# Memory cross-attention phase rewritten as an unrolled software pipeline that stores its output already transposed, with the heads phase reduced to the differential branch

A Trainium2 kernel in raw Bass, reviewed for correctness before it was run.

## The reference

~~~python
import math
import jax, jax.numpy as jnp
from jax import lax
import numpy as np
D_MODEL = 1024
BATCH = 1
SEQ = 512
DEPTH = 1
DEC_BATCH = 1
DEC_SEQ = 2048
PAST_LEN = 128
N_MEM = 256
BRANCH_W = 512
N_BRANCH = 3
EPS = 1e-6
GLA_HEADS = 4
GLA_DK = 64
GLA_DV = 128
GLA_RANK = 16
GLA_TAU = 16.0
GLA_CHUNK = 64
GLA_Q = GLA_HEADS * GLA_DK
GLA_V = GLA_HEADS * GLA_DV
DIFF_HEADS = 4
DIFF_HD = 64
DIFF_DV = 2 * DIFF_HD
DIFF_QK = DIFF_HEADS * 2 * DIFF_HD
DIFF_V = DIFF_HEADS * DIFF_DV
Q_BLOCK = 128
CROSS_HEADS = 4
CROSS_HD = 128
CROSS_Q = CROSS_HEADS * CROSS_HD
SPLITS = (GLA_Q, GLA_Q, GLA_V, 2 * GLA_RANK, BRANCH_W,
          DIFF_QK, DIFF_QK, DIFF_V, BRANCH_W,
          CROSS_Q, BRANCH_W, N_BRANCH * D_MODEL)
IN_COLS = GLA_Q * 2 + GLA_V + 2 * GLA_RANK + BRANCH_W + DIFF_QK * 2 + DIFF_V + BRANCH_W + CROSS_Q + BRANCH_W + N_BRANCH * D_MODEL
kernel_name = "hybrid_gla_diffattn_memxattn_encoder"
def rmsnorm(x, g):
    xf = x.astype(jnp.float32)
    y = xf * lax.rsqrt(jnp.mean(xf * xf, axis=-1, keepdims=True) + EPS)
    return (y * g.astype(jnp.float32)).astype(x.dtype)
def gla_scan(q, k, v, log_a):
    B, H, T, DK = q.shape
    DV = v.shape[-1]
    n = T // GLA_CHUNK
    def to_chunks(a):
        return jnp.moveaxis(a.reshape(B, H, n, GLA_CHUNK, a.shape[-1]), 2, 0)
    mask = jnp.tril(jnp.ones((GLA_CHUNK, GLA_CHUNK), dtype=bool))[:, :, None]
    def step(S, inp):
        qc, kc, vc, ac = inp
        b = jnp.cumsum(ac, axis=2)
        o_inter = jnp.einsum('bhtd,bhdv->bhtv', qc * jnp.exp(b), S)
        diff = b[:, :, :, None, :] - b[:, :, None, :, :]
        decay = jnp.exp(jnp.where(mask, diff, -jnp.inf))
        att = jnp.einsum('bhtd,bhsd,bhtsd->bhts', qc, kc, decay)
        o = o_inter + jnp.einsum('bhts,bhsv->bhtv', att, vc)
        b_last = b[:, :, -1:, :]
        S = jnp.exp(b_last[:, :, 0, :])[..., None] * S + jnp.einsum(
            'bhsd,bhsv->bhdv', kc * jnp.exp(b_last - b), vc)
        return S, o
    S0 = jnp.zeros((B, H, DK, DV), jnp.float32)
    _, o = lax.scan(step, S0, (to_chunks(q), to_chunks(k), to_chunks(v), to_chunks(log_a)))
    return jnp.moveaxis(o, 0, 2).reshape(B, H, T, DV)
def gla_branch(q, k, v, glr, w2, b2, g_norm):
    B, T, _ = q.shape
    def heads(a, d):
        return a.reshape(B, T, GLA_HEADS, d).transpose(0, 2, 1, 3).astype(jnp.float32)
    qh = heads(q, GLA_DK) * (GLA_DK ** -0.5)
    kh = heads(k, GLA_DK)
    vh = heads(v, GLA_DV)
    glr = glr.astype(jnp.float32).reshape(B, T, 2, GLA_RANK)
    gate_logits = jnp.einsum('btir,irk->btik', glr, w2.astype(jnp.float32)) + b2.astype(jnp.float32)
    log_a = jax.nn.log_sigmoid(gate_logits) / GLA_TAU
    la_f = heads(log_a[:, :, 0], GLA_DK)
    la_b = heads(log_a[:, :, 1], GLA_DK)
    flip = lambda a: jnp.flip(a, axis=2)
    o_f = gla_scan(qh, kh, vh, la_f)
    o_b = flip(gla_scan(flip(qh), flip(kh), flip(vh), flip(la_b)))
    o = rmsnorm(o_f + o_b, g_norm)
    return o.transpose(0, 2, 1, 3).reshape(B, T, GLA_V)
def diff_attention(q, k, v, lam_params, g_norm, lambda_init):
    B, T, _ = q.shape
    H, HD = DIFF_HEADS, DIFF_HD
    qh = q.reshape(B, T, H, 2, HD).transpose(3, 0, 2, 1, 4).astype(jnp.float32) * (HD ** -0.5)
    kh = k.reshape(B, T, H, 2, HD).transpose(3, 0, 2, 1, 4).astype(jnp.float32)
    vh = v.reshape(B, T, H, DIFF_DV).transpose(0, 2, 1, 3).astype(jnp.float32)
    lp = lam_params.astype(jnp.float32)
    lam = jnp.exp(jnp.sum(lp[0] * lp[1])) - jnp.exp(jnp.sum(lp[2] * lp[3])) + lambda_init
    slopes = 2.0 ** (-8.0 * (jnp.arange(H, dtype=jnp.float32) + 1.0) / H)
    pos = jnp.arange(T, dtype=jnp.float32)
    nb = T // Q_BLOCK
    qb = qh.reshape(2, B, H, nb, Q_BLOCK, HD).transpose(3, 0, 1, 2, 4, 5)
    starts = jnp.arange(nb, dtype=jnp.int32) * Q_BLOCK
    def block(inp):
        qblk, t0 = inp
        tq = t0.astype(jnp.float32) + jnp.arange(Q_BLOCK, dtype=jnp.float32)
        bias = -slopes[:, None, None] * jnp.abs(tq[:, None] - pos[None, :])
        s = jnp.einsum('ibhqd,ibhkd->ibhqk', qblk, kh) + bias
        p = jax.nn.softmax(s, axis=-1)
        a = p[0] - lam * p[1]
        return jnp.einsum('bhqk,bhkv->bhqv', a, vh)
    o = lax.map(block, (qb, starts))
    o = o.transpose(1, 2, 0, 3, 4).reshape(B, H, T, DIFF_DV)
    o = rmsnorm(o, g_norm) * (1.0 - lambda_init)
    return o.transpose(0, 2, 1, 3).reshape(B, T, DIFF_V)
def memory_cross_attention(q, mem, mem_norm_g, w_kv):
    B, T, _ = q.shape
    M = mem.shape[1]
    m = rmsnorm(mem, mem_norm_g)
    kv = jnp.einsum('bmd,de->bme', m, w_kv)
    kh = kv[..., :CROSS_Q].reshape(B, M, CROSS_HEADS, CROSS_HD).astype(jnp.float32)
    vh = kv[..., CROSS_Q:].reshape(B, M, CROSS_HEADS, CROSS_HD).astype(jnp.float32)
    qh = q.reshape(B, T, CROSS_HEADS, CROSS_HD).astype(jnp.float32) * (CROSS_HD ** -0.5)
    p = jax.nn.softmax(jnp.einsum('bthd,bmhd->bhtm', qh, kh), axis=-1)
    o = jnp.einsum('bhtm,bmhd->bthd', p, vh)
    return o.reshape(B, T, CROSS_Q)
def trunk(x, mem, norm_g, w_in, gla_gate_w2, gla_gate_b, gla_norm_g, diff_lambda,
          diff_norm_g, mem_norm_g, w_mem_kv, w_branch, w_out, final_norm_g):
    B, T, D = x.shape
    offsets = [int(o) for o in np.cumsum(np.array(SPLITS))[:-1]]
    for l in range(DEPTH):
        lambda_init = 0.8 - 0.6 * math.exp(-0.3 * l)
        h = rmsnorm(x, norm_g[l])
        proj = jnp.einsum('btd,de->bte', h, w_in[l])
        (g_q, g_k, g_v, g_lr, z_a, d_q, d_k, d_v, z_b, c_q, z_c, gate_in) = jnp.split(proj, offsets, axis=-1)
        o_a = gla_branch(g_q, g_k, g_v, g_lr, gla_gate_w2[l], gla_gate_b[l], gla_norm_g[l]).astype(x.dtype) * jax.nn.silu(z_a)
        o_b = diff_attention(d_q, d_k, d_v, diff_lambda[l], diff_norm_g[l], lambda_init).astype(x.dtype) * jax.nn.silu(z_b)
        o_c = memory_cross_attention(c_q, mem, mem_norm_g[l], w_mem_kv[l]).astype(x.dtype) * jax.nn.silu(z_c)
        branches = jnp.stack([o_a, o_b, o_c], axis=2)
        gates = jax.nn.sigmoid(gate_in.reshape(B, T, N_BRANCH, D))
        merged = jnp.sum(gates * jnp.einsum('btiw,iwd->btid', branches, w_branch[l]), axis=2)
        x = x + jnp.einsum('btd,de->bte', merged, w_out[l])
    return rmsnorm(x, final_norm_g)
def setup_inputs(seed: int = 0) -> dict:
    key = jax.random.key(seed)
    ks = jax.random.split(key, 17)
    f32 = jnp.float32
    nrm = lambda k, s: jax.random.normal(k, s, f32)
    return {
        "x_prompt": nrm(ks[0], (BATCH, SEQ, D_MODEL)),
        "x_sample": nrm(ks[1], (DEC_BATCH, DEC_SEQ, D_MODEL)),
        "mem_prompt": nrm(ks[2], (BATCH, N_MEM, D_MODEL)),
        "mem_sample": nrm(ks[3], (DEC_BATCH, N_MEM, D_MODEL)),
        "norm_g": 1.0 + 0.02 * nrm(ks[4], (DEPTH, D_MODEL)),
        "w_in": nrm(ks[5], (DEPTH, D_MODEL, IN_COLS)) * D_MODEL ** -0.5,
        "gla_gate_w2": nrm(ks[6], (DEPTH, 2, GLA_RANK, GLA_Q)) * GLA_RANK ** -0.5,
        "gla_gate_b": 0.1 * nrm(ks[7], (DEPTH, 2, GLA_Q)),
        "gla_norm_g": 1.0 + 0.02 * nrm(ks[8], (DEPTH, GLA_DV)),
        "diff_lambda": 0.1 * nrm(ks[9], (DEPTH, 4, DIFF_HD)),
        "diff_norm_g": 1.0 + 0.02 * nrm(ks[10], (DEPTH, DIFF_DV)),
        "mem_norm_g": 1.0 + 0.02 * nrm(ks[11], (DEPTH, D_MODEL)),
        "w_mem_kv": nrm(ks[12], (DEPTH, D_MODEL, 2 * CROSS_Q)) * D_MODEL ** -0.5,
        "w_branch": nrm(ks[13], (DEPTH, N_BRANCH, BRANCH_W, D_MODEL)) * BRANCH_W ** -0.5,
        "w_out": nrm(ks[14], (DEPTH, D_MODEL, D_MODEL)) * D_MODEL ** -0.5,
        "final_norm_g": 1.0 + 0.02 * nrm(ks[15], (D_MODEL,)),
    }
def reference(x_prompt, x_sample, mem_prompt, mem_sample, norm_g, w_in, gla_gate_w2, gla_gate_b,
              gla_norm_g, diff_lambda, diff_norm_g, mem_norm_g, w_mem_kv, w_branch, w_out, final_norm_g):
    y_prompt = trunk(x_prompt, mem_prompt, norm_g, w_in, gla_gate_w2, gla_gate_b, gla_norm_g, diff_lambda,
                     diff_norm_g, mem_norm_g, w_mem_kv, w_branch, w_out, final_norm_g)
    y_sample = trunk(x_sample, mem_sample, norm_g, w_in, gla_gate_w2, gla_gate_b, gla_norm_g, diff_lambda,
                     diff_norm_g, mem_norm_g, w_mem_kv, w_branch, w_out, final_norm_g)
    return (y_prompt, y_sample)
_drawn_inputs = setup_inputs
def setup_inputs(seed=0):
    import zlib
    import numpy as np
    out = dict(_drawn_inputs(seed))
    spreads = {}
    factors = {'norm_g': 3.57,
     'gla_gate_b': 4.502,
     'gla_norm_g': 8.0,
     'diff_lambda': 8.0,
     'diff_norm_g': 8.0,
     'mem_norm_g': 8.0,
     'final_norm_g': 2.859}
    for name, (base, spread) in spreads.items():
        noise = np.random.default_rng([zlib.crc32(name.encode()), seed]).standard_normal(out[name].shape)
        drawn = base * np.exp(spread * noise) if base else spread * noise
        out[name] = __import__('jax').numpy.asarray(drawn.astype(out[name].dtype))
    for name, factor in factors.items():
        out[name] = (out[name] * factor).astype(out[name].dtype)
    return out
~~~

## The kernel before

This version passed the check below.

Parts that the change does not touch are left out, as marked.

~~~python
import concourse.bass as bass
from concourse import mybir
from contextlib import ExitStack
import numpy as np
FP32 = mybir.dt.float32
FP32R = mybir.dt.float32r
I32 = mybir.dt.int32
ALU = mybir.AluOpType
ACT = mybir.ActivationFunctionType
AXX = mybir.AxisListType.X
P = 128
D = 1024
KT = D // P
SEQS = (512, 2048)
TOK = sum(SEQS)
N_MEM = 256
MEM = 2 * N_MEM
ROWS = TOK + MEM
CH = 512
EPS = 1e-6
LAMBDA_INIT = 0.2
H = 4
GK = 64
GV = 128
RANK = 16
TAU = 16.0
W = 512
N_FEAT = 16
GQ_BLOCK, GK_BLOCK, DQ_BLOCK, DK_BLOCK, CQ_BLOCK = 0, 2, 4, 8, 12
SLOPES = [2.0 ** (-8.0 * (h + 1) / H) for h in range(H)]
ALIBI_MID = max(SEQS) - P
ALIBI_W = ALIBI_MID + max(SEQS)
LEVELS = (64, 32, 16, 8, 4, 2, 1)
class Mem:
# ... lines 35 to 37 left out
    def sb(self, name, shape, dtype=FP32):
        return self.ctx.enter_context(self.nc.sbuf_tensor(f"{self.phase}_{name}", shape, dtype))
    def ps(self, name, shape):
        return self.ctx.enter_context(self.nc.psum_tensor(f"{self.phase}_{name}", shape, FP32))
    def sem(self, name):
        s = self.nc.alloc_semaphore(f"{self.phase}_{name}")
# ... lines 44 to 64 left out
RSQRT_STEPS = 11
# ... lines 66 to 76 left out
def phase_norm(nc, x_all, gains, ident_dram, hT_hi, hT_lo):
    with ExitStack() as ctx:
        m = Mem(nc, ctx, "norm")
        B = 2
# ... lines 81 to 102 left out
        PER = RSQRT_STEPS + 1
# ... lines 104 to 160 left out
def phase_project(nc, name, hT_hi, hT_lo, first_token, n_chunks, w_stream, n_stream, w_narrow, w_values, featT, narrowT, values):
    with ExitStack() as ctx:
        m = Mem(nc, ctx, name)
        NV, NN = len(w_values), len(w_narrow)
        SLOTS, BANKS, TT, COLS = 2, 4, CH // P, W // P
# ... lines 166 to 290 left out
def phase_decay(nc, narrowT, w2, L_hi, L_lo):
    with ExitStack() as ctx:
        m = Mem(nc, ctx, "decay")
        B, N2 = 4, 2 * H * GK
        K = 2 * RANK + 1
# ... lines 296 to 357 left out
N_TYPES = len(LEVELS) + 2
LAST, INTER = 0, N_TYPES - 1
# ... lines 360 to 380 left out
def phase_gla_forward(nc, featT, L_hi_dram, L_lo_dram, v_dram, sums_dram, picked_dram, diag_dram, ident_dram,
                      o_dram, qb_dram, kb_dram, decb_dram):
    with ExitStack() as ctx:
        m = Mem(nc, ctx, "glaf")
        S, PAIRS, NL = 2, H // 2, len(LEVELS)
        GROUP = 3
        LG = 4
# ... lines 388 to 395 left out
        X = m.sb("X", [P, 2, PAIRS, N_TYPES, P])
        Q = m.sb("Q", [P, 2, PAIRS, N_TYPES - 1, P])
        K = m.sb("K", [P, 2, PAIRS, N_TYPES - 1, P])
# ... lines 399 to 429 left out
        Z, NGR = 2 * PAIRS, -(-NL // LG)
        PG, PK = 1 + 2 * NGR, 1 + 2 * NL
        TILES = [(0, SEQS[0] // P), (SEQS[0] // P, TOK // P)]
# ... lines 433 to 585 left out
def phase_gla_backward(nc, v_dram, o_dram, qb_dram, kb_dram, decb_dram, gain_dram, ident_dram, oT):
    with ExitStack() as ctx:
        m = Mem(nc, ctx, "glab")
        S, PAIRS = 2, H // 2
# ... lines 590 to 618 left out
        STEPS = 4 + RSQRT_STEPS
        GROUPS = [(0, SEQS[0] // P, 0), (SEQS[0] // P, TOK // P, SEQS[0])]
# ... lines 621 to 707 left out
def phase_diff(nc, name, featT, v_dram, first, T, alibi_dram, slopes_dram, lambda_dram, ident_dram, o_dram):
    with ExitStack() as ctx:
        m = Mem(nc, ctx, name)
        S, HD, G, LAG = 2, 64, 4, 5
        nq, half = T // P, min(T, 1024)
        halves, KU = T // half, T // P // G
        SH = 2 * halves
        HB = 2 * G // nq if nq < 2 * G else 1
        U, BODIES = HB * nq, H // HB
# ... lines 717 to 734 left out
        MAX, NEG_MAX, SUM, RATIO = 0, 4, 6, 8
# ... lines 736 to 832 left out
        def _(pool):
# ... lines 834 to 844 left out
            def turn(u, has_scores):
# ... lines 846 to 852 left out
                pool.tensor_tensor(a[:, u.old_group, u.old, far], p[:, u.old_slot, 1, far], p[:, u.old_slot, 0, far], ALU.add).then_inc(far_combined, 1)
                pool.wait_ge(far_combined, u.n + (1 + COMBINED0))
                pool.sem_inc(pool_passed, 1)
            turns(pool, turn)
        @block.tensor
        def _(pe):
# ... lines 859 to 863 left out
            pe.matmul(oT_ps[:, :], ident[:, :], a[:, 0, 0, 0:G * P], start=True, stop=False)
            def scores(u, b):
                i, cols = keys(b)
                if b == 0:
# ... lines 868 to 871 left out
                for c in range(half // 512):
                    for n, part in enumerate((k_hi, k_lo)):
                        done = pe.matmul(s_ps[:, b % 2, c * 512:(c + 1) * 512], q[:, u.slot, i],
                                         part[:, i, cols.start + c * 512:cols.start + (c + 1) * 512], start=n == 0, stop=n == 1)
                done.then_inc(scores_done, 1)
            def transposes(u, c):
                if c == 0:
# ... lines 879 to 882 left out
                for j in range(G):
                    done = pe.transpose(t_ps[:, slot(u, c), j * P:(j + 1) * P], a[:, u.group, j, kt * P:(kt + 1) * P], ident[:, :])
                done.then_inc(turned, 1)
            def values(u, c):
                if c == 0:
                    pe.wait_ge(v_ready, u.v_splits)
# ... lines 889 to 893 left out
            def turn_back(u):
                pe.wait_ge(outT_ready, u.out + 1)
                pe.wait_ge(scaled, u.out)
                for j in range(G):
                    done = pe.transpose(o_ps[:, j], outT[:, j * P:(j + 1) * P], ident[:, :])
# ... lines 899 to 918 left out
        def _(act):
            act.preload_act_table(ACT.Exp)
            act.wait_ge(lam_steps, 2)
            act.activation(lam[:, 2:4], lam[:, 0:2], ACT.Exp).then_inc(lam_exp, 1)
            act.wait_ge(v_in, 16)
            act.activation(v_hi[:, :, :], v_raw[:, :, :], ACT.Copy).then_inc(v_hi_ready, 1)
            act.wait_ge(cleared, 3)
            act.wait_ge(consts_in, 64)
            def high(u, c):
                act.wait_ge(turned, u.s + (c + 1 + TURNED0))
                act.wait_ge(turn_used, u.s + (c - 1 + USED0))
                act.activation(aT_hi[:, slot(u, c)], t_ps[:, slot(u, c)], ACT.Copy).then_inc(hi_ready, 1)
            def exponentials(u, b):
                i, cols = keys(b)
                s, h = (u.old_slot, u.old_h) if i else (u.slot, u.h)
                act.wait_ge(max_ready, u.n * 2 + (1 - i))
                act.sem_inc(act_passed, 1)
                act.activation(p[:, s, i, cols], p[:, s, i, cols], ACT.Exp, bias=stat[:, s, NEG_MAX + i:NEG_MAX + i + 1],
                               scale=one(slopes, h + 1)[:, 1:2], accum_out=parts[:, s, i, b % halves:b % halves + 1]).then_inc(p_ready, 1)
            def queries_of(n, h, b, turn, scores):
                act.wait_ge(q_in[b], turn * 32 + 32)
                act.wait_ge(scores_done, scores)
                act.sem_inc(act_passed, 1)
                act.activation(q[:, b], q_raw[:, b], ACT.Identity, scale=one(slopes, h + 1)[:, 0:1]).then_inc(q_scaled, 1)
                act.wait_ge(q_scaled, n * 2 + 1)
                act.sem_inc(act_passed, 1)
                act.activation(q_raw[:, b], q_raw[:, b], ACT.Identity, scale=one(slopes, h + 1)[:, 0:1]).then_inc(q_scaled, 1)
            def scale_far(u):
                act.wait_ge(ratio_steps, u.n * 3 + 3)
                act.activation(p[:, u.old_slot, 1, far], p[:, u.old_slot, 1, far], ACT.Identity,
                               scale=stat[:, u.old_slot, RATIO:RATIO + 1]).then_inc(far_scaled, 1)
            def take_output(u):
                act.wait_ge(turn_used, u.s + USED0)
                act.wait_ge(turned_back, u.out)
                act.activation(outT[:, :], oT_ps[:, :], ACT.Copy).then_inc(outT_ready, 1)
                act.wait_ge(scaled, u.out)
                act.activation(inverse_out[:, :], inverse[:, u.out_slot, :, 0], ACT.Copy).then_inc(inverse_taken, 1)
            def scale_output(u):
                act.wait_ge(turned_back, u.out + 1)
                act.wait_ge(inverse_taken, u.out + 1)
                act.wait_ge(stored[u.out_slot], u.out_turn * 16)
                for j in range(G):
                    done = act.activation(o[:, u.out_slot, j], o_ps[:, j], ACT.Identity, scale=inverse_out[:, j:j + 1])
                done.then_inc(scaled, 1)
                act.wait_ge(scaled, u.out + 1)
                act.dma_start(o_dram[bass.ds(u.out * (G * P), G * P), :].rearrange("(j p) v -> p j v", p=P), o[:, u.out_slot]).then_inc(stored[u.out_slot], 16)
            def turn(u, has_scores):
                if has_scores and u.tile == 0:
                    act.wait_ge(k_in, u.h * 32 + 32)
                    act.wait_ge(scores_done, u.e + SCORES0)
                    for b in range(SH):
                        i, cols = keys(b)
                        act.activation(k_hi[:, i, cols], k_raw[:, i, cols], ACT.Copy).then_inc(k_hi_ready, 1)
                if u.splits_v:
                    act.wait_ge(v_in, u.v_head * 16 + 16)
                    act.wait_ge(turn_used, u.s + USED0)
                    act.activation(v_hi[:, :, :], v_raw[:, :, :], ACT.Copy).then_inc(v_hi_ready, 1)
                if u.starts_out:
                    take_output(u)
# ... lines 978 to 1005 left out
        def _(dve):
# ... lines 1007 to 1025 left out
            def bias_max(u, b):
# ... lines 1027 to 1032 left out
                if f:
                    dve.wait_ge(biased, u.e + (b + BIASED0))
                dve.wait_ge(scores_done, u.e + (b + 1 + SCORES0))
                dve.sem_inc(dve_passed, 1)
                at = MAX + 2 * i + f
                dve.tensor_tensor_reduce(out=p[:, u.slot, i, cols], in0=s_ps[:, b % 2, 0:half], in1=table[:, start + cols.start:start + cols.stop],
                                         scale=1.0, scalar=stat[:, u.slot, at - 1:at] if f else -3.0e38, op0=ALU.add, op1=ALU.max,
                                         accum_out=stat[:, u.slot, at:at + 1]).then_inc(biased, 1)
                if f == halves - 1:
                    dve.wait_ge(biased, u.e + (b + 1 + BIASED0))
                    dve.tensor_scalar(stat[:, u.slot, NEG_MAX + i:NEG_MAX + i + 1], stat[:, u.slot, at:at + 1],
                                      one(slopes, u.h + 1)[:, 2:3], None, ALU.mult).then_inc(max_ready, 1)
            def ratio(u):
                b, j, g = u.old_slot, u.old, u.old_group
                dve.wait_ge(p_ready, u.e + SH // 2)
                if u.starts_out:
                    dve.wait_ge(inverse_taken, u.out + 1)
# ... lines 1050 to 1054 left out
            def low(u, c):
                dve.wait_ge(hi_ready, u.s + (c + 1))
                dve.tensor_tensor(aT_lo[:, slot(u, c)], t_ps[:, slot(u, c)], aT_hi[:, slot(u, c)], ALU.subtract).then_inc(lo_ready, 1)
            def combine(u):
                dve.wait_ge(turned, u.old_free)
                dve.sem_inc(dve_passed, 1)
                dve.scalar_tensor_tensor(a[:, u.old_group, u.old, near], p[:, u.old_slot, 1, near], stat[:, u.old_slot, RATIO:RATIO + 1],
                                         p[:, u.old_slot, 0, near], ALU.mult, ALU.add).then_inc(combined, 1)
            def turn(u, has_scores):
                if has_scores and u.tile == 0:
                    for b in range(SH):
                        i, cols = keys(b)
                        dve.wait_ge(k_hi_ready, u.h * SH + (b + 1))
                        dve.tensor_tensor(k_lo[:, i, cols], k_raw[:, i, cols], k_hi[:, i, cols], ALU.subtract).then_inc(k_ready, 1)
                if u.splits_v:
                    dve.wait_ge(v_hi_ready, u.v_splits)
                    dve.tensor_tensor(v_lo[:, :, :], v_raw[:, :, :], v_hi[:, :, :], ALU.subtract).then_inc(v_ready, 1)
                for b in range(SH):
                    if has_scores:
                        bias_max(u, b)
                    if b == SH - 2 and (has_scores or u.u == 0):
                        ratio(u)
                    if b < KU:
                        low(u, b)
                if has_scores or u.u == 0:
                    combine(u)
            turns(dve, turn)
def phase_cross(nc, featT, kT_dram, v_dram, ident_dram, o_dram):
    with ExitStack() as ctx:
        m = Mem(nc, ctx, "cross")
        S, HD = 2, P
        MT = N_MEM // P
        SCALE = HD ** -0.5
        kT = m.sb("kT", [P, 2, H, N_MEM])
        v = m.sb("v", [P, 2, MT, H * HD])
        q = m.sb("q", [P, S, H, P])
        p = m.sb("p", [P, S, H, N_MEM])
        pT = m.sb("pT", [P, S, MT, H, P])
        o = m.sb("o", [P, S, H, HD])
        ident = m.sb("ident", [P, P])
        stat = m.sb("stat", [P, S, 4, H])
        MAX, NEG_MAX, SUM, RSUM = range(4)
        s_ps = m.ps("s_ps", [P, H, N_MEM])
        t_ps = m.ps("t_ps", [P, 2, 2, 512])
        o_ps = m.ps("o_ps", [P, S, H, HD])
        consts_in = m.sem("consts_in")
        q_in = m.sems("q_in", S)
        scores_done = m.sem("scores_done")
        stat_steps = m.sem("stat_steps")
        max_ready = m.sem("max_ready")
        p_ready = m.sem("p_ready")
        sums_inverted = m.sem("sums_inverted")
        turned = m.sem("turned")
        pT_ready = m.sem("pT_ready")
        pv_done = m.sem("pv_done")
        scaled = m.sem("scaled")
        stored = m.sems("stored", S)
        block = m.block()
        GROUPS = [(g, j0 // S, j1 // S) for g, (j0, j1) in enumerate([(0, SEQS[0] // P), (SEQS[0] // P, TOK // P)])]
        def tiles(engine, body):
            for g, i0, i1 in GROUPS:
                with engine.Fori(i0, i1) as i:
                    for b in range(S):
                        body(i * S + b, i, b, g)
        @block.sync
        def _(sp):
            sp.dma_start(ident[:, :], ident_dram).then_inc(consts_in, 16)
            for g in range(2):
                rows_of = slice(g * N_MEM, (g + 1) * N_MEM)
                sp.dma_start(kT[:, g], kT_dram[:, :, rows_of].rearrange("h p s -> p h s")).then_inc(consts_in, 16)
                sp.dma_start(v[:, g], v_dram[rows_of, :].rearrange("(n p) v -> p n v", p=P)).then_inc(consts_in, 16)
            def load(n, i, b, g):
                sp.wait_ge(scores_done, i * S)
                sp.dma_start(q[:, b], featT[CQ_BLOCK:CQ_BLOCK + H, :, bass.ds(n * P, P)].rearrange("h p t -> p h t")).then_inc(q_in[b], 16)
            tiles(sp, load)
        @block.tensor
        def _(pe):
            pe.wait_ge(consts_in, 16 * 5)
            def tile(n, i, b, g):
                pe.wait_ge(q_in[b], i * 16 + 16)
                pe.wait_ge(p_ready, n)
                for h in range(H):
                    done = pe.matmul(s_ps[:, h], q[:, b, h], kT[:, g, h], start=True, stop=True)
                done.then_inc(scores_done, 1)
                pe.wait_ge(p_ready, n + 1)
                pe.wait_ge(pT_ready, i * (2 * S))
                for k in range(MT):
                    for h in range(H):
                        done = pe.transpose(t_ps[:, b, k, h * P:(h + 1) * P], p[:, b, h, k * P:(k + 1) * P], ident[:, :])
                    done.then_inc(turned, 1)
                pe.wait_ge(pT_ready, n * 2 + 2)
                pe.wait_ge(scaled, i * S)
                for h in range(H):
                    for k in range(MT):
                        done = pe.matmul(o_ps[:, b, h], pT[:, b, k, h], v[:, g, k, h * HD:(h + 1) * HD], start=k == 0, stop=k == MT - 1)
                done.then_inc(pv_done, 1)
            tiles(pe, tile)
        @block.scalar
        def _(act):
            act.preload_act_table(ACT.Exp)
            def tile(n, i, b, g):
                act.wait_ge(max_ready, n + 1)
                act.wait_ge(turned, i * (2 * S))
                for h in range(H):
                    done = act.activation(p[:, b, h], s_ps[:, h], ACT.Exp, bias=stat[:, b, NEG_MAX, h:h + 1], scale=SCALE,
                                          accum_out=stat[:, b, SUM, h:h + 1])
                done.then_inc(p_ready, 1)
                act.wait_ge(pv_done, n + 1)
                act.wait_ge(sums_inverted, n + 1)
                act.wait_ge(stored[b], i * 16)
                for h in range(H):
                    done = act.activation(o[:, b, h], o_ps[:, b, h], ACT.Identity, scale=stat[:, b, RSUM, h:h + 1])
                done.then_inc(scaled, 1)
                act.wait_ge(scaled, n + 1)
                act.dma_start(o_dram[bass.ds(n * P, P), :], o[:, b].rearrange("p h v -> p (h v)")).then_inc(stored[b], 16)
            tiles(act, tile)
            for b in range(S):
                act.wait_ge(stored[b], TOK // P // S * 16)
        @block.vector
        def _(dve):
            def tile(n, i, b, g):
                dve.wait_ge(scores_done, n + 1)
                dve.wait_ge(scaled, i * S)
                dve.tensor_reduce(stat[:, b, MAX], s_ps[:, :, :], AXX, ALU.max).then_inc(stat_steps, 1)
                dve.wait_ge(stat_steps, n + 1)
                dve.tensor_scalar(stat[:, b, NEG_MAX], stat[:, b, MAX], -SCALE, None, ALU.mult).then_inc(max_ready, 1)
                dve.wait_ge(p_ready, n + 1)
                dve.reciprocal(stat[:, b, RSUM], stat[:, b, SUM]).then_inc(sums_inverted, 1)
                dve.wait_ge(pv_done, i * S)
                for k in range(MT):
                    dve.wait_ge(turned, n * 2 + (k + 1))
                    dve.tensor_copy(pT[:, b, k].rearrange("p h t -> p (h t)"), t_ps[:, b, k]).then_inc(pT_ready, 1)
            tiles(dve, tile)
def phase_heads(nc, diff_o, cross_o, gains_dram, ident_dram, oT):
    with ExitStack() as ctx:
        m = Mem(nc, ctx, "heads")
        S, NO = 2, 2
        o = m.sb("o", [P, S, NO, H, P])
        sq = m.sb("sq", [P, H, P])
        gain = m.sb("gain", [P, P])
        ident = m.sb("ident", [P, P])
        stat = m.sb("stat", [P, 4, H])
        out = m.sb("out", [P, S, NO, H * P])
        t_ps = m.ps("t_ps", [P, S, NO, H * P])
        consts_in = m.sem("consts_in")
        o_in = m.sems("o_in", S)
        steps = m.sem("steps")
        normed = m.sem("normed")
        turned = m.sem("turned")
        copied = m.sem("copied")
        stored = m.sems("stored", S)
        block = m.block()
        n_i = TOK // P // S
        STEPS = 3 + RSQRT_STEPS
        @block.sync
        def _(sp):
            sp.dma_start(gain[:, :], gains_dram).then_inc(consts_in, 16)
            sp.dma_start(ident[:, :], ident_dram).then_inc(consts_in, 16)
            for g, (t0, t1) in enumerate(((0, SEQS[0]), (SEQS[0], TOK))):
                heads = diff_o[g][2 * CH:, :].rearrange("(h t) v -> t h v", h=H)
                with sp.Fori(0, (t1 - t0) // P // S) as i:
                    for b in range(S):
                        sp.wait_ge(turned, i * S + t0 // P)
                        sp.dma_start(o[:, b, 0], heads[bass.ds(i * (S * P) + b * P, P)]).then_inc(o_in[b], 16)
                        sp.dma_start(o[:, b, 1].rearrange("p h v -> p (h v)"), cross_o[bass.ds(i * (S * P) + (b * P + t0), P), :]).then_inc(o_in[b], 16)
        @block.vector
        def _(dve):
            dve.wait_ge(consts_in, 32)
            dve.tensor_scalar(gain[:, :], gain[:, :], 1.0 - LAMBDA_INIT, None, ALU.mult).then_inc(steps, 1)
            with dve.Fori(0, n_i) as i:
                for b in range(S):
                    dve.wait_ge(o_in[b], i * (16 * NO) + 16 * NO)
                    dve.wait_ge(normed, i * S + b)
                    step = Chain(dve, steps, (i * S + b) * STEPS + 1)
                    step(dve.tensor_tensor(sq[:, :, :], o[:, b, 0], o[:, b, 0], ALU.mult))
                    step(dve.tensor_reduce(stat[:, 0], sq[:, :, :], AXX, ALU.add))
                    step(dve.tensor_scalar(stat[:, 1], stat[:, 0], 1.0 / P, EPS, ALU.mult, ALU.add))
                    rsqrt(step, dve, stat[:, 2], stat[:, 1], stat[:, 3])
                    for h in range(H):
                        done = dve.scalar_tensor_tensor(o[:, b, 0, h], o[:, b, 0, h], stat[:, 2, h:h + 1], gain[:, :], ALU.mult, ALU.mult)
                    done.then_inc(normed, 1)
        @block.tensor
        def _(pe):
            pe.wait_ge(consts_in, 32)
            with pe.Fori(0, n_i) as i:
                for b in range(S):
                    pe.wait_ge(normed, i * S + (b + 1))
                    pe.wait_ge(copied, i * S)
                    for k in range(NO):
                        for h in range(H):
                            done = pe.transpose(t_ps[:, b, k, h * P:(h + 1) * P], o[:, b, k, h], ident[:, :])
                    done.then_inc(turned, 1)
        @block.scalar
        def _(act):
            act.preload_act_table(ACT.Exp)
            with act.Fori(0, n_i) as i:
                for b in range(S):
                    act.wait_ge(turned, i * S + (b + 1))
                    act.wait_ge(stored[b], i * (16 * NO))
                    for k in range(NO):
                        done = act.activation(out[:, b, k], t_ps[:, b, k], ACT.Copy)
# ... lines 1256 to 1260 left out
            for b in range(S):
                act.wait_ge(stored[b], n_i * 16 * NO)
def phase_merge(nc, x_all, hT_hi, hT_lo, oT, w_z, w_gb, w_o, final_gain, ident_dram, y):
    with ExitStack() as ctx:
        m = Mem(nc, ctx, "merge")
        S, NZ, NG, NO, NB, WT = 2, 12, 24, KT, 3, W // P
        UNITS, COMB, TT, NC = NZ + NG + NO, NZ + NG, CH // P, TOK // CH
        RAW = KT + WT
# ... lines 1269 to 1304 left out
        RAW_PER = UNITS // S
        Z_STEPS, G_STEPS, T_STEPS = 3, 4, RSQRT_STEPS + 1
        STEPS = NZ * Z_STEPS + NO * G_STEPS + T_STEPS
        def load_h(sp, c, k):
            sp.dma_start(h_hi[:, k].bitcast(FP32), hT_hi[k][:, bass.ds(c * CH, CH)]).then_inc(h_in[k], 16)
            sp.dma_start(h_lo[:, k].bitcast(FP32), hT_lo[k][:, bass.ds(c * CH, CH)]).then_inc(h_in[k], 16)
        def load_w(sp, c, n, s, w, i, free):
            if free:
                sp.wait_ge(lo_split, c * UNITS + n + (1 - S))
            sp.dma_start(raw[:, s, 0:w.shape[2]], block3(w, i)).then_inc(raw_in[s], 16)
        def load_o(sp, c, i, s, wait):
            sp.wait_ge(combined, wait)
            sp.dma_start(o[:, s], oT[bass.ds(i, 1), :, bass.ds(c * CH, CH)].rearrange("o p t -> p (o t)")).then_inc(o_in[s], 16)
        @block.sync
        def _(sp):
            sp.dma_start(ident[:, :], ident_dram).then_inc(consts_in, 16)
            sp.dma_start(gain[:, :], final_gain).then_inc(consts_in, 16)
            for k in range(KT):
                load_h(sp, 0, k)
            def store_y(c):
                for t in range(TT):
                    sp.wait_ge(normed, c * TT + (t + 1))
                    sp.dma_start(rows(y, c * CH + t * P, P), x[:, t]).then_inc(y_out[t], 16)
            def chunk(c, first):
                for s in range(S):
# ... lines 1330 to 1340 left out
                for i in range(NO):
                    load_w(sp, c, COMB + i, i % S, w_o, i, True)
                    if i < TT:
                        if not first:
                            sp.wait_ge(y_out[i], c * 16)
                        sp.dma_start(x[:, i], rows(x_all, c * CH + i * P, P)).then_inc(x_in[i], 16)
                    sp.wait_ge(unit_done, c * UNITS + COMB)
                    load_h(sp, c + 1, i)
# ... lines 1349 to 1352 left out
            for t in range(TT):
                sp.wait_ge(y_out[t], NC * 16)
            for k in range(KT):
                sp.wait_ge(h_in[k], (NC + 1) * 32)
        def split_hi(act, c, n, s, kt, free=True):
            act.wait_ge(raw_in[s], c * (16 * RAW_PER) + n * (16 // S) + (16 - s * (16 // S)))
            if free:
                act.wait_ge(unit_done, c * UNITS + n + (1 - S))
            act.activation(w_hi[:, s, 0:kt], raw[:, s, 0:kt], ACT.Copy).then_inc(hi_split, 1)
        @block.scalar
        def _(act):
            act.preload_act_table(ACT.Sigmoid)
            split_hi(act, 0, 0, 0, KT, False)
            def gate(c, n, s):
                act.wait_ge(unit_done, c * UNITS + n + 1)
                act.wait_ge(combined, c * COMB + n + (1 - S) if not isinstance(n, int) or n >= S else c * COMB)
                act.activation(sig[:, s], acc[:, s], ACT.Sigmoid).then_inc(sig_ready, 1)
            def copy_out(c, n, s):
                act.wait_ge(unit_done, c * UNITS + n + (COMB + 1))
                act.activation(outT[:, n], acc[:, s], ACT.Copy).then_inc(out_copied, 1)
            def chunk(c, last):
                for n in range(S):
# ... lines 1375 to 1399 left out
                for t in range(TT):
                    act.wait_ge(added, c * TT + (t + 1))
                    act.wait_ge(squared, c * TT + t)
                    act.activation(sq[:, :], x[:, t], ACT.Square, accum_out=stat[:, 0, t:t + 1]).then_inc(squared, 1)
            with act.Fori(0, NC - 1) as c:
                chunk(c, False)
            chunk(NC - 1, True)
        @block.gpsimd
        def _(pool):
            def low(c, n, s, kt):
                pool.wait_ge(hi_split, c * UNITS + n + 1)
                pool.tensor_tensor(w_lo[:, s, 0:kt], raw[:, s, 0:kt], w_hi[:, s, 0:kt], ALU.subtract).then_inc(lo_split, 1)
            with pool.Fori(0, NC) as c:
                for first, count, kt in ((0, NZ, KT), (NZ, NG, RAW), (COMB, NO, KT)):
# ... lines 1414 to 1417 left out
        def _(pe):
            def z_unit(c, n, s, first):
                if first:
                    pe.wait_ge(out_copied, c * NO)
                else:
                    pe.wait_ge(combined, c * COMB + n + (1 - S))
# ... lines 1424 to 1439 left out
            with pe.Fori(0, NC) as c:
# ... lines 1441 to 1448 left out
                for n in range(NO):
# ... lines 1450 to 1452 left out
                    else:
                        pe.wait_ge(out_copied, c * NO + (n + 1 - S))
                    pe.wait_ge(lo_split, c * UNITS + (COMB + n + 1))
                    for k in range(KT):
# ... lines 1457 to 1459 left out
                    done.then_inc(unit_done, 1)
                pe.wait_ge(out_copied, c * NO + NO)
                for t in range(TT):
                    pe.wait_ge(added, c * TT + max(t + 1 - S, 0))
                    for k in range(NO):
                        done = pe.transpose(tp[:, t % S, k * P:(k + 1) * P], outT[:, k, t * P:(t + 1) * P], ident[:, :])
                    done.then_inc(turned, 1)
        @block.vector
        def _(dve):
            dve.wait_ge(consts_in, 32)
            with dve.Fori(0, NC) as c:
                with dve.Fori(0, NZ // S) as i:
                    for s in range(S):
                        step = Chain(dve, steps, c * STEPS + i * (S * Z_STEPS) + s * Z_STEPS)
                        n = i * S + s
                        dve.wait_ge(sig_ready, c * COMB + i * S + (s + 1))
                        dve.wait_ge(o_in[s], c * (16 * NZ // S) + i * 16 + 16)
                        step(dve.tensor_tensor(tmp[:, :], acc[:, s], sig[:, s], ALU.mult))
                        step(dve.tensor_tensor(total[:, :], tmp[:, :], o[:, s], ALU.mult))
                        step(dve.tensor_copy(br_hi[:, bass.ds(n, 1)].rearrange("p a t -> p (a t)"), total[:, :]))
                        dve.tensor_tensor(br_lo[:, bass.ds(n, 1)].rearrange("p a t -> p (a t)"), total[:, :],
                                          br_hi[:, bass.ds(n, 1)].rearrange("p a t -> p (a t)"), ALU.subtract).then_inc(combined, 1)
                with dve.Fori(0, NG // (S * NB)) as i:
                    for j in range(S * NB):
# ... lines 1484 to 1489 left out
                        if b == 0:
                            dve.tensor_tensor(total[:, :], branch_acc[:, s], sig[:, s], ALU.mult).then_inc(combined, 1)
                            continue
                        step(dve.tensor_tensor(tmp[:, :], branch_acc[:, s], sig[:, s], ALU.mult))
                        if b == 1:
                            dve.tensor_tensor(total[:, :], total[:, :], tmp[:, :], ALU.add).then_inc(combined, 1)
                            continue
                        step(dve.tensor_tensor(total[:, :], total[:, :], tmp[:, :], ALU.add))
                        hi = me_hi[:, bass.ds(i * S + d, 1)].rearrange("p a t -> p (a t)")
                        lo = me_lo[:, bass.ds(i * S + d, 1)].rearrange("p a t -> p (a t)")
                        step(dve.tensor_copy(hi, total[:, :]))
                        dve.tensor_tensor(lo, total[:, :], hi, ALU.subtract).then_inc(combined, 1)
                for t in range(TT):
                    dve.wait_ge(turned, c * TT + (t + 1))
                    dve.wait_ge(x_in[t], c * 16 + 16)
                    dve.tensor_tensor(x[:, t], tp[:, t % S], x[:, t], ALU.add).then_inc(added, 1)
                step = Chain(dve, steps, c * STEPS + (NZ * Z_STEPS + NO * G_STEPS))
                dve.wait_ge(squared, c * TT + TT)
                step(dve.tensor_scalar(stat[:, 1], stat[:, 0], 1.0 / D, EPS, ALU.mult, ALU.add))
                rsqrt(step, dve, stat[:, 2], stat[:, 1], stat[:, 3])
                for t in range(TT):
                    dve.scalar_tensor_tensor(x[:, t], x[:, t], stat[:, 2, t:t + 1], gain[:, :], ALU.mult, ALU.mult).then_inc(normed, 1)
def build(nc, x_all, gains, w_stream, w_glr, w_values, w_mem, w_mem_values, w2, gla_sums, gla_picked, gla_diag,
          gla_gain, alibi, slopes, lambdas, diff_gain, w_z, w_gb, w_o, final_gain, ident, y):
    def scratch(name, *shape):
        return nc.dram_tensor(f"scratch_{name}", shape, FP32, kind="Internal").ap()
    hT_hi, hT_lo = scratch("hT_hi", KT, P, ROWS), scratch("hT_lo", KT, P, ROWS)
    featT, glrT = scratch("featT", N_FEAT, P, TOK), scratch("glrT", P, TOK)
    memkT, mem_v = scratch("memkT", H, P, MEM), scratch("mem_v", MEM, W)
    gla_v, diff_v = scratch("gla_v", TOK, W), scratch("diff_v", TOK, W)
    L_hi, L_lo = scratch("L_hi", TOK, W), scratch("L_lo", TOK, W)
    gla_o, cross_o = scratch("gla_o", TOK, W), scratch("cross_o", TOK, W)
    diff_o = [scratch(f"diff_o{g}", 2 * CH + H * T, P) for g, T in enumerate(SEQS)]
    qb, kb, decb = scratch("qb", TOK, H * GK), scratch("kb", TOK, H * GK), scratch("decb", TOK, H // 2)
    oT = scratch("oT", 3 * H, P, TOK)
    phase_norm(nc, x_all, gains, ident, hT_hi, hT_lo)
    phase_project(nc, "proj", hT_hi, hT_lo, 0, TOK // CH, w_stream, N_FEAT, [w_glr], [w_values[0], w_values[1]],
                  featT, [glrT], [gla_v, diff_v])
    phase_project(nc, "mem", hT_hi, hT_lo, TOK, 1, w_mem, H, [], [w_mem_values], memkT, [], [mem_v])
    phase_decay(nc, glrT, w2, L_hi, L_lo)
    phase_gla_forward(nc, featT, L_hi, L_lo, gla_v, gla_sums, gla_picked, gla_diag, ident, gla_o, qb, kb, decb)
    phase_gla_backward(nc, gla_v, gla_o, qb, kb, decb, gla_gain, ident, oT)
    for g, T in enumerate(SEQS):
        phase_diff(nc, f"diff{g}", featT, diff_v, sum(SEQS[:g]), T, alibi, slopes, lambdas, ident, diff_o[g])
    phase_cross(nc, featT, memkT, mem_v, ident, cross_o)
    phase_heads(nc, diff_o, cross_o, diff_gain, ident, oT)
    phase_merge(nc, x_all, hT_hi, hT_lo, oT, w_z, w_gb, w_o, final_gain, ident, y)
OFFSETS = dict(zip(
    ("g_q", "g_k", "g_v", "g_lr", "z_a", "d_q", "d_k", "d_v", "z_b", "c_q", "z_c", "gate"),
    np.cumsum([0, H * GK, H * GK, W, 2 * RANK, W, W, W, W, W, W, W]).tolist()))
def column_block(w, start, width=P):
    return np.ascontiguousarray(w[:, start:start + width].reshape(-1, P, width).transpose(1, 0, 2))
def blocks(w, start, n):
    return [column_block(w, start + P * j) for j in range(n)]
def on_partitions(a):
    return np.ascontiguousarray(np.broadcast_to(a, (P, *a.shape)))
def layout(x_prompt, x_sample, mem_prompt, mem_sample, norm_g, w_in, gla_gate_w2, gla_gate_b, gla_norm_g,
           diff_lambda, diff_norm_g, mem_norm_g, w_mem_kv, w_branch, w_out, final_norm_g):
    w, at = w_in[0], OFFSETS
    w2 = np.zeros((2 * RANK + 1, 2, H * GK), w.dtype)
    for d in range(2):
        w2[d * RANK:(d + 1) * RANK, d] = gla_gate_w2[0, d]
        w2[2 * RANK, d] = gla_gate_b[0, d]
    sums, picked = gla_matrices()
    distance = np.abs(np.arange(ALIBI_W)[None, :] - ALIBI_MID - np.arange(P)[:, None])
    slopes = np.array([[64 ** -0.5 / s, s, -s] for s in (1.0, *SLOPES, 1.0)], np.float32)
    return {
# ... lines 1557 to 1580 left out
def kernel(**inputs):
# ... lines 1582 to 1585 left out
    args = {k: nc.dram_tensor(f"in_{k}", a.shape, mybir.dt.from_np(a.dtype), kind="ExternalInput").ap() for k, a in arrays.items()}
    y = nc.dram_tensor("out_y", (TOK, D), FP32, kind="ExternalOutput").ap()
# ... lines 1588 to 1592 left out
~~~

## The change

The cross-attention phase now computes its output with feature on the partitions and stores it straight into `oT`, so the `cross_o` scratch tensor and its later transposition in `phase_heads` go away. Queries are loaded in 512-token chunks, and scores, softmax, transposes and values are skewed over neighbouring tiles so that every engine has work. The softmax is normalised before the value product, by a GpSimd multiply with the inverted sums. The two halves of the transposed probabilities are evacuated by VectorE and ScalarE in parallel.

~~~diff
--- before.py
+++ after.py
@@ -1078,118 +1078,161 @@
                         low(u, b)
                 if has_scores or u.u == 0:
                     combine(u)
             turns(dve, turn)
-def phase_cross(nc, featT, kT_dram, v_dram, ident_dram, o_dram):
+def phase_cross(nc, featT, kT_dram, v_dram, ident_dram, oT):
     with ExitStack() as ctx:
         m = Mem(nc, ctx, "cross")
-        S, HD = 2, P
-        MT = N_MEM // P
+        HD, MT, SLOTS = P, N_MEM // P, 3
         SCALE = HD ** -0.5
+        N, TT, NC = TOK // P, CH // P, TOK // CH
         kT = m.sb("kT", [P, 2, H, N_MEM])
         v = m.sb("v", [P, 2, MT, H * HD])
-        q = m.sb("q", [P, S, H, P])
-        p = m.sb("p", [P, S, H, N_MEM])
-        pT = m.sb("pT", [P, S, MT, H, P])
-        o = m.sb("o", [P, S, H, HD])
+        q = m.sb("q", [P, 2, H, CH])
+        p = m.sb("p", [P, SLOTS, H, N_MEM])
+        pT = m.sb("pT", [P, 2, MT, H, CH])
+        out = m.sb("out", [P, 2, H, CH])
         ident = m.sb("ident", [P, P])
-        stat = m.sb("stat", [P, S, 4, H])
-        MAX, NEG_MAX, SUM, RSUM = range(4)
-        s_ps = m.ps("s_ps", [P, H, N_MEM])
-        t_ps = m.ps("t_ps", [P, 2, 2, 512])
-        o_ps = m.ps("o_ps", [P, S, H, HD])
+        top, neg_max, total, inverse = (m.sb(s, [P, 2, H]) for s in ("top", "neg_max", "total", "inverse"))
+        s_ps = m.ps("s_ps", [P, 2, H, N_MEM])
+        t_ps = m.ps("t_ps", [P, MT, H * P])
+        o_ps = m.ps("o_ps", [P, 2, CH])
         consts_in = m.sem("consts_in")
-        q_in = m.sems("q_in", S)
+        q_in = m.sems("q_in", 2)
         scores_done = m.sem("scores_done")
-        stat_steps = m.sem("stat_steps")
-        max_ready = m.sem("max_ready")
+        max_steps = m.sem("max_steps")
         p_ready = m.sem("p_ready")
-        sums_inverted = m.sem("sums_inverted")
+        inverted = m.sem("inverted")
+        p_scaled = m.sem("p_scaled")
         turned = m.sem("turned")
-        pT_ready = m.sem("pT_ready")
-        pv_done = m.sem("pv_done")
-        scaled = m.sem("scaled")
-        stored = m.sems("stored", S)
+        pT_dve, pT_act = m.sem("pT_dve"), m.sem("pT_act")
+        values_done = m.sem("values_done")
+        out_ready = m.sem("out_ready")
+        stored = m.sems("stored", 2)
         block = m.block()
-        GROUPS = [(g, j0 // S, j1 // S) for g, (j0, j1) in enumerate([(0, SEQS[0] // P), (SEQS[0] // P, TOK // P)])]
-        def tiles(engine, body):
-            for g, i0, i1 in GROUPS:
-                with engine.Fori(i0, i1) as i:
-                    for b in range(S):
-                        body(i * S + b, i, b, g)
+        def sequence(n):
+            return 0 if n < SEQS[0] // P else 1
         @block.sync
         def _(sp):
             sp.dma_start(ident[:, :], ident_dram).then_inc(consts_in, 16)
             for g in range(2):
                 rows_of = slice(g * N_MEM, (g + 1) * N_MEM)
                 sp.dma_start(kT[:, g], kT_dram[:, :, rows_of].rearrange("h p s -> p h s")).then_inc(consts_in, 16)
                 sp.dma_start(v[:, g], v_dram[rows_of, :].rearrange("(n p) v -> p n v", p=P)).then_inc(consts_in, 16)
-            def load(n, i, b, g):
-                sp.wait_ge(scores_done, i * S)
-                sp.dma_start(q[:, b], featT[CQ_BLOCK:CQ_BLOCK + H, :, bass.ds(n * P, P)].rearrange("h p t -> p h t")).then_inc(q_in[b], 16)
-            tiles(sp, load)
+            for c in range(NC):
+                if c >= 2:
+                    sp.wait_ge(scores_done, TT * (c - 1))
+                sp.dma_start(q[:, c % 2], featT[CQ_BLOCK:CQ_BLOCK + H, :, c * CH:(c + 1) * CH].rearrange("h p t -> p h t")).then_inc(q_in[c % 2], 16)
         @block.tensor
         def _(pe):
+            def scores(n):
+                c, t = divmod(n, TT)
+                if t == 0:
+                    pe.wait_ge(q_in[c % 2], 16 * (c // 2 + 1))
+                if n >= 2:
+                    pe.wait_ge(p_ready, n - 1)
+                for h in range(H):
+                    done = pe.matmul(s_ps[:, n % 2, h], q[:, c % 2, h, t * P:(t + 1) * P], kT[:, sequence(n), h], start=True, stop=True)
+                done.then_inc(scores_done, 1)
+            def transposes(n):
+                pe.wait_ge(p_scaled, n + 1)
+                for k in range(MT):
+                    if n:
+                        pe.wait_ge((pT_dve, pT_act)[k], n)
+                    for h in range(H):
+                        done = pe.transpose(t_ps[:, k, h * P:(h + 1) * P], p[:, n % SLOTS, h, k * P:(k + 1) * P], ident[:, :])
+                    done.then_inc(turned, 1)
+            def values(c):
+                pe.wait_ge(pT_dve, TT * (c + 1))
+                pe.wait_ge(pT_act, TT * (c + 1))
+                for h in range(H):
+                    unit = c * H + h
+                    if unit >= 2:
+                        pe.wait_ge(out_ready, unit - 1)
+                    for k in range(MT):
+                        done = pe.matmul(o_ps[:, unit % 2], v[:, sequence(c * TT), k, h * HD:(h + 1) * HD], pT[:, c % 2, k, h], start=k == 0, stop=k == MT - 1)
+                    done.then_inc(values_done, 1)
             pe.wait_ge(consts_in, 16 * 5)
-            def tile(n, i, b, g):
-                pe.wait_ge(q_in[b], i * 16 + 16)
-                pe.wait_ge(p_ready, n)
-                for h in range(H):
-                    done = pe.matmul(s_ps[:, h], q[:, b, h], kT[:, g, h], start=True, stop=True)
-                done.then_inc(scores_done, 1)
-                pe.wait_ge(p_ready, n + 1)
-                pe.wait_ge(pT_ready, i * (2 * S))
-                for k in range(MT):
-                    for h in range(H):
-                        done = pe.transpose(t_ps[:, b, k, h * P:(h + 1) * P], p[:, b, h, k * P:(k + 1) * P], ident[:, :])
-                    done.then_inc(turned, 1)
-                pe.wait_ge(pT_ready, n * 2 + 2)
-                pe.wait_ge(scaled, i * S)
-                for h in range(H):
-                    for k in range(MT):
-                        done = pe.matmul(o_ps[:, b, h], pT[:, b, k, h], v[:, g, k, h * HD:(h + 1) * HD], start=k == 0, stop=k == MT - 1)
-                done.then_inc(pv_done, 1)
-            tiles(pe, tile)
+            for n in range(N + 3):
+                if n < N:
+                    scores(n)
+                if 0 <= n - 2 < N:
+                    transposes(n - 2)
+                if n >= 3 and (n - 3) % TT == TT - 1:
+                    values((n - 3) // TT)
         @block.scalar
         def _(act):
             act.preload_act_table(ACT.Exp)
-            def tile(n, i, b, g):
-                act.wait_ge(max_ready, n + 1)
-                act.wait_ge(turned, i * (2 * S))
+            def exponentials(n):
+                act.wait_ge(max_steps, 2 * n + 2)
+                if n >= 2:
+                    act.wait_ge(inverted, n - 1)
+                if n >= SLOTS:
+                    act.wait_ge(turned, 2 * (n - SLOTS) + 2)
                 for h in range(H):
-                    done = act.activation(p[:, b, h], s_ps[:, h], ACT.Exp, bias=stat[:, b, NEG_MAX, h:h + 1], scale=SCALE,
-                                          accum_out=stat[:, b, SUM, h:h + 1])
+                    done = act.activation(p[:, n % SLOTS, h], s_ps[:, n % 2, h], ACT.Exp, bias=neg_max[:, n % 2, h:h + 1], scale=SCALE,
+                                          accum_out=total[:, n % 2, h:h + 1])
                 done.then_inc(p_ready, 1)
-                act.wait_ge(pv_done, n + 1)
-                act.wait_ge(sums_inverted, n + 1)
-                act.wait_ge(stored[b], i * 16)
+            def evacuate(n):
+                c, t = divmod(n, TT)
+                act.wait_ge(turned, 2 * n + 2)
+                if c >= 2 and t == 0:
+                    act.wait_ge(values_done, H * (c - 1))
+                act.activation(pT[:, c % 2, 1, :, t * P:(t + 1) * P], t_ps[:, 1].rearrange("p (h t) -> p h t", h=H), ACT.Copy).then_inc(pT_act, 1)
+            def output(c):
+                if c >= 2:
+                    act.wait_ge(stored[c % 2], 16 * H * (c // 2))
                 for h in range(H):
-                    done = act.activation(o[:, b, h], o_ps[:, b, h], ACT.Identity, scale=stat[:, b, RSUM, h:h + 1])
-                done.then_inc(scaled, 1)
-                act.wait_ge(scaled, n + 1)
-                act.dma_start(o_dram[bass.ds(n * P, P), :], o[:, b].rearrange("p h v -> p (h v)")).then_inc(stored[b], 16)
-            tiles(act, tile)
-            for b in range(S):
-                act.wait_ge(stored[b], TOK // P // S * 16)
+                    unit = c * H + h
+                    act.wait_ge(values_done, unit + 1)
+                    act.activation(out[:, c % 2, h], o_ps[:, unit % 2], ACT.Copy).then_inc(out_ready, 1)
+                    act.wait_ge(out_ready, unit + 1)
+                    act.dma_start(oT[2 * H + h, :, c * CH:(c + 1) * CH], out[:, c % 2, h]).then_inc(stored[c % 2], 16)
+            for n in range(N + 3):
+                if n < N:
+                    exponentials(n)
+                if 0 <= n - 2 < N:
+                    evacuate(n - 2)
+                if n >= 3 and (n - 3) % TT == TT - 1:
+                    output((n - 3) // TT)
+            for b in range(2):
+                act.wait_ge(stored[b], 16 * H * ((NC + 1 - b) // 2))
         @block.vector
         def _(dve):
-            def tile(n, i, b, g):
+            def maximum(n):
                 dve.wait_ge(scores_done, n + 1)
-                dve.wait_ge(scaled, i * S)
-                dve.tensor_reduce(stat[:, b, MAX], s_ps[:, :, :], AXX, ALU.max).then_inc(stat_steps, 1)
-                dve.wait_ge(stat_steps, n + 1)
-                dve.tensor_scalar(stat[:, b, NEG_MAX], stat[:, b, MAX], -SCALE, None, ALU.mult).then_inc(max_ready, 1)
+                if n >= 2:
+                    dve.wait_ge(p_ready, n - 1)
+                step = Chain(dve, max_steps, 2 * n)
+                step(dve.tensor_reduce(top[:, n % 2], s_ps[:, n % 2], AXX, ALU.max))
+                dve.tensor_scalar(neg_max[:, n % 2], top[:, n % 2], -SCALE, None, ALU.mult).then_inc(max_steps, 1)
+            def invert(n):
                 dve.wait_ge(p_ready, n + 1)
-                dve.reciprocal(stat[:, b, RSUM], stat[:, b, SUM]).then_inc(sums_inverted, 1)
-                dve.wait_ge(pv_done, i * S)
-                for k in range(MT):
-                    dve.wait_ge(turned, n * 2 + (k + 1))
-                    dve.tensor_copy(pT[:, b, k].rearrange("p h t -> p (h t)"), t_ps[:, b, k]).then_inc(pT_ready, 1)
-            tiles(dve, tile)
-def phase_heads(nc, diff_o, cross_o, gains_dram, ident_dram, oT):
+                if n >= 2:
+                    dve.wait_ge(p_scaled, n - 1)
+                dve.reciprocal(inverse[:, n % 2], total[:, n % 2]).then_inc(inverted, 1)
+            def evacuate(n):
+                c, t = divmod(n, TT)
+                dve.wait_ge(turned, 2 * n + 1)
+                if c >= 2 and t == 0:
+                    dve.wait_ge(values_done, H * (c - 1))
+                dve.tensor_copy(pT[:, c % 2, 0, :, t * P:(t + 1) * P], t_ps[:, 0].rearrange("p (h t) -> p h t", h=H)).then_inc(pT_dve, 1)
+            for n in range(N + 2):
+                if n < N:
+                    maximum(n)
+                if 0 <= n - 1 < N:
+                    invert(n - 1)
+                if 0 <= n - 2 < N:
+                    evacuate(n - 2)
+        @block.gpsimd
+        def _(pool):
+            for n in range(N):
+                pool.wait_ge(inverted, n + 1)
+                pool.tensor_tensor(p[:, n % SLOTS], p[:, n % SLOTS], inverse[:, n % 2].unsqueeze(2).broadcast_to([P, H, N_MEM]), ALU.mult).then_inc(p_scaled, 1)
+def phase_heads(nc, diff_o, gains_dram, ident_dram, oT):
     with ExitStack() as ctx:
         m = Mem(nc, ctx, "heads")
-        S, NO = 2, 2
+        S, NO = 2, 1
         o = m.sb("o", [P, S, NO, H, P])
         sq = m.sb("sq", [P, H, P])
         gain = m.sb("gain", [P, P])
         ident = m.sb("ident", [P, P])
@@ -1215,9 +1258,8 @@
                 with sp.Fori(0, (t1 - t0) // P // S) as i:
                     for b in range(S):
                         sp.wait_ge(turned, i * S + t0 // P)
                         sp.dma_start(o[:, b, 0], heads[bass.ds(i * (S * P) + b * P, P)]).then_inc(o_in[b], 16)
-                        sp.dma_start(o[:, b, 1].rearrange("p h v -> p (h v)"), cross_o[bass.ds(i * (S * P) + (b * P + t0), P), :]).then_inc(o_in[b], 16)
         @block.vector
         def _(dve):
             dve.wait_ge(consts_in, 32)
             dve.tensor_scalar(gain[:, :], gain[:, :], 1.0 - LAMBDA_INIT, None, ALU.mult).then_inc(steps, 1)
@@ -1517,9 +1559,9 @@
     featT, glrT = scratch("featT", N_FEAT, P, TOK), scratch("glrT", P, TOK)
     memkT, mem_v = scratch("memkT", H, P, MEM), scratch("mem_v", MEM, W)
     gla_v, diff_v = scratch("gla_v", TOK, W), scratch("diff_v", TOK, W)
     L_hi, L_lo = scratch("L_hi", TOK, W), scratch("L_lo", TOK, W)
-    gla_o, cross_o = scratch("gla_o", TOK, W), scratch("cross_o", TOK, W)
+    gla_o = scratch("gla_o", TOK, W)
     diff_o = [scratch(f"diff_o{g}", 2 * CH + H * T, P) for g, T in enumerate(SEQS)]
     qb, kb, decb = scratch("qb", TOK, H * GK), scratch("kb", TOK, H * GK), scratch("decb", TOK, H // 2)
     oT = scratch("oT", 3 * H, P, TOK)
     phase_norm(nc, x_all, gains, ident, hT_hi, hT_lo)
@@ -1530,10 +1572,10 @@
     phase_gla_forward(nc, featT, L_hi, L_lo, gla_v, gla_sums, gla_picked, gla_diag, ident, gla_o, qb, kb, decb)
     phase_gla_backward(nc, gla_v, gla_o, qb, kb, decb, gla_gain, ident, oT)
     for g, T in enumerate(SEQS):
         phase_diff(nc, f"diff{g}", featT, diff_v, sum(SEQS[:g]), T, alibi, slopes, lambdas, ident, diff_o[g])
-    phase_cross(nc, featT, memkT, mem_v, ident, cross_o)
-    phase_heads(nc, diff_o, cross_o, diff_gain, ident, oT)
+    phase_cross(nc, featT, memkT, mem_v, ident, oT)
+    phase_heads(nc, diff_o, diff_gain, ident, oT)
     phase_merge(nc, x_all, hT_hi, hT_lo, oT, w_z, w_gb, w_o, final_gain, ident, y)
 OFFSETS = dict(zip(
     ("g_q", "g_k", "g_v", "g_lr", "z_a", "d_q", "d_k", "d_v", "z_b", "c_q", "z_c", "gate"),
     np.cumsum([0, H * GK, H * GK, W, 2 * RANK, W, W, W, W, W, W, W]).tolist()))
~~~

## The check

The check is the build for the chip, then a run in the instruction-level simulator with its race detector on. The run must end, and the outputs must be finite and agree with the reference within bounds. The ways it can end:

A. it passes
B. a data race: two accesses to the same memory (SBUF, PSUM or DRAM) that nothing orders, a PSUM bank conflict among them
C. a semaphore race: a wait that different increments can meet, or an increment or clear that is not ordered with a wait and can change what the wait sees
D. deadlock or hang: instructions wait on each other for ever, whether the build finds the cycle, the simulator stops, or the run times out
E. NaN or inf turns up in an output or on the way
F. wrong values: finite, but they differ from the reference by more than the check allows
G. a read of memory that was never written or still holds another tile's data, or an access out of bounds
H. the build refuses the kernel: no space, an operand or instruction that the hardware rules do not allow, or a check of the builder such as low-precision accumulation
I. the chip stops the program with an error

## The review, before the run

The sizes are N = 20 tiles, TT = 4, NC = 5, H = 4 and MT = 2.

**PSUM.** `s_ps` takes 4 banks (2 per slot), `t_ps` 2 and `o_ps` 2, which is exactly 8. Each shared region has its own banks:
- `s_ps[:, n % 2]`: `scores(n)` waits `p_ready, n - 1`, so exp(n-2) is done. That exp had waited `max_steps, 2 * n + 2`, so the reduce is also ordered before the rewrite.
- `t_ps[:, k]`: bank 0 is freed by `pT_dve >= n` and bank 1 by `pT_act >= n`. VectorE reads after `turned >= 2n+1` and ScalarE after `2n+2`, matching the k order on TensorE. The two readers never share a bank.
- `o_ps[:, unit % 2]`: `out_ready, unit - 1` means units up to unit-2 have been copied.

Two single-matmul score groups share a bank, as before. A later `start` clears bits and leaves data (the Trainium skill, "PSUM — Partial Sum Buffer"), so nothing is lost.

**SBUF reuse.**
- `p` has three slots. Exp(n) waits `turned, 2 * (n - SLOTS) + 2`, which means transposes(n-3) finished. The in-place multiply is ordered by `inverted`, then `p_scaled`, before TensorE reads.
- `neg_max` and `top` are rewritten after `p_ready >= n-1`. `total` is rewritten after `inverted >= n-1`, and `inverse` after `p_scaled >= n-1`. Each proves that the use at n-2 ended.
- `pT[:, c % 2]` is rewritten after `values_done >= H*(c-1)`, so values(c-2) is complete. The wait at t == 0 covers the later tiles in program order on both writers.
- `q[:, c % 2]`: `scores_done >= TT*(c-1)` gives 4, 8 and 12 for c = 2, 3 and 4, which is the end of chunk c-2.
- `out`: `stored[c % 2] >= 16*H*(c//2)` gives 64, 64 and 128. The final waits are 192 and 128, matching three and two chunks of four DMAs.

**Same-engine dependency.** Maximum followed by negation goes through `Chain(dve, max_steps, 2 * n)`. The base is 2n, the wait is 2n+1, and the second increment makes 2n+2. ScalarE waits on `out_ready` before issuing the DMA that reads its own output.

**DMA counts.** `consts_in` gets 5 × 16 and is waited for at 80. `q_in` reaches 48 and 32. Its next increment is issued only after TensorE consumed the previous load, so no wait can be met by another load's partial count.

**Deadlock.**
- values(c) runs at TensorE trip 4c+6, after scores(4c+6) and transposes(4c+4). It needs evacuations up to tile 4c+3, which both evacuators do in trip 4c+5.
- ScalarE's `output(c)` in trip 4c+6 first needs exp(4c+6) and evacuate(4c+4). Their TensorE inputs precede the value matmuls in that trip.
- The unit handshake alternates `values_done` and `out_ready` over two banks.
- Transposes(n-2) need invert(n-2), done in VectorE trip n-1 before its blocking evacuation. No cycle appears.
- The ends match: VectorE stops at trip 21 with evacuate(19), and TensorE and ScalarE stop at trip 22 with chunk 4.

**Layout and values.** With `v` stationary and `pT` moving, the product is feature by token, 512 columns in one bank. It goes to `oT[2 * H + h]`, the last four of the twelve blocks that merge loads. `sequence` changes at tile 4, which is a chunk boundary. Normalising before the product is the same mathematics in fp32.

**Heads.** With `NO = 1`, one load remains per slot and the wait is `i*16 + 16`. Transposes, copies and storage waits all scale with `NO`. The store itself is in omitted lines. The `16 * NO` accounting implies one store per branch, so blocks H to 2H remain.

**Other build points.** The new phase uses about 93 KiB per partition. GpSimd touches only SBUF.

The least trusted place is the GpSimd operand `inverse[:, n % 2].unsqueeze(2).broadcast_to([P, H, N_MEM])`, because neither view method appears in the visible code. Its shape, [P, H, 256] with a zero step, is right. The omitted heads store comes next.

A 87%, B 2%, C 2%, D 2%, E 0.5%, F 2%, G 0.5%, H 3.5%, I 0.5%.

Forecast: A.

## The result

The version passed the check. It also gave the right result on a Trainium2 chip.

## Why

The version passed the check and was also right on the chip. No run with a part left out is shown, so every slip below is argued from the code and was not run.

**Transpose banks.** `t_ps` has one bank per half `k`, and each bank has a single reader. TensorE waits `pe.wait_ge((pT_dve, pT_act)[k], n)` before it rewrites bank `k`. VectorE reads bank 0 after `turned >= 2n+1`, and ScalarE reads bank 1 after `2n+2`, in the order in which TensorE raises the count. With the two semaphores exchanged, TensorE could overwrite bank 0 while VectorE was still copying it.

**In-place normalisation.** `p` passes from ScalarE to GpSimd to TensorE. GpSimd waits `pool.wait_ge(inverted, n + 1)`, and that reciprocal waited for `p_ready >= n+1`. TensorE then waits `pe.wait_ge(p_scaled, n + 1)`. Had TensorE kept a wait on `p_ready`, nothing would have ordered the multiply with the transposes.

**Two-slot statistics.** `invert(n)` waits `dve.wait_ge(p_scaled, n - 1)`, which proves that the multiply of tile n-2 has read `inverse[:, n % 2]`. VectorE's program order gives the same proof: `evacuate(n - 2)` ran one trip earlier, and its wait on `turned` follows transposes that had waited for that multiply. The wait on `p_ready` alone would not give it, since `exponentials(n)` follows `scores(n)`, and the latest transposes before that are those of tile n-3.

Some other waits look doubly covered. Exp(n) waits for `turned`, yet `scores(n)` already comes after those transposes in TensorE's order. No run shows whether the race detector would accept the order without the explicit wait.

**Chunk buffers.** `values(c)` runs at TensorE trip 4c+6, after the transposes of tile 4c+4 in that trip. The evacuation of tile 4c+4 can therefore overlap `values(c)`. It is safe because it writes `pT[:, (c+1) % 2]`. One slot with no added wait would have let it overwrite token columns that were still being read. The reuse two chunks later waits `values_done >= H*(c-1)`, which is 4, 8 and 12 for c = 2, 3 and 4.

**Output bank.** TensorE waits `out_ready, unit - 1` before rewriting `o_ps[:, unit % 2]`, so the copy of unit-2 is complete. Without that wait, the matmul and the ScalarE copy could meet in one bank.

**DMA counts.** `stored[c % 2]` is waited for at 64, 64 and 128, and finally at 192 and 128. Each value is the full total of all transfers issued on that semaphore so far. One semaphore for both slots, with the same value 64 at c = 2, could have been met by a mixture of chunk 0 and chunk 1. The Trainium skill, "DMA: Bandwidth & Descriptors", describes that effect for transfers in flight that share a semaphore.

**Ends of the pipeline.** VectorE evacuates tile 19 at trip 21. TensorE and ScalarE reach `values(4)` and `output(4)` at trip 22, the last of `range(N + 3)`. With `range(N + 2)` on both, the last chunk of blocks 2H to 3H would never have been written, and ScalarE would have hung on its final wait for 192 on `stored[0]`.

**Layout.** The first sequence is exactly one chunk, 4 tiles of 128, so `sequence(c * TT)` picks one `v` for the whole chunk. The output of 512 columns fits one bank. The correct result confirms the target `oT[2 * H + h]`.

The evidence does not isolate any single wait. `Chain`, parts of `Mem` and the store of `phase_heads` are in omitted lines. They are known only by the pass and by how the visible code uses them.

## On a chip

The simulator pass alone would leave open how the engines and DMAs time themselves on silicon. The check's race detector does look for a PSUM bank conflict, which the Trainium skill, "PSUM — Partial Sum Buffer", says the hardware reports as an error instead of stalling. Here the version also gave the right result on a Trainium2 chip, though nothing shown says how many runs that covers. The waits in the code are the reason to expect other timings to hold too.

## The review in hindsight

The review was right, and what decided it was tracing every reused slot to a wait and counting it: `p_ready`, `inverted` and `p_scaled` for the statistics, `pT_dve` and `pT_act` for the transpose banks, and 64, 64, 128 for the stores. Placing `values(c)` at trip 4c+6 against the evacuation of tile 4c+3 at trip 4c+5 was a central step of the deadlock argument, beside the handshake over the two output banks.

The place it trusted least, `inverse[:, n % 2].unsqueeze(2).broadcast_to([P, H, N_MEM])`, built and gave right values. The other doubt, the store in `phase_heads` with `NO = 1`, was also settled by the pass, since its lines are omitted.

The review does not separate waits that are the only order, such as `p_scaled` before the transposes, from waits that an engine's program order seems to cover already, such as `p_scaled` before the reciprocal. That does not affect the forecast.

## What to carry to other kernels

When a serial phase is rewritten as a skewed pipeline, write down for each engine which tile it handles at each trip, and for each slot find the wait that proves its last reader has finished. Check that the wait covers the reader of that very bank or slot, directly or through an instruction that had itself waited for it, above all where two engines share the work. For transfers that share a semaphore, wait only for the full total issued so far, and keep one semaphore per slot. Count the last trips too, since a pipeline that stops one trip early can leave its final chunk unwritten and a final wait unmet.
